# A change to a kernel

A Trainium2 kernel in raw Bass. Each change is traced through the code before it is run; then its result is given, and at the end why.

## The inputs

From the reference program:

~~~python
D_MODEL = 1024
BATCH = 1
SEQ = 512
DEPTH = 2
SWA_Q_HEADS = 8
SWA_KV_HEADS = 2
SWA_HEAD_DIM = 64
WINDOW = 128
ROT_DIM = SWA_HEAD_DIM // 4
ROPE_THETA = 500000.0
GDN_HEADS = 4
GDN_HEAD_DIM = 128
CONV_K = 4
GDN_CHUNK = 64
RET_HEADS = 4
RET_QK_DIM = 256
RET_V_DIM = 512
RET_CHUNK = 128
XPOS_THETA = 10000.0
N_GROUPS = 4
EXPERTS_PER_GROUP = 8
N_EXPERTS = N_GROUPS * EXPERTS_PER_GROUP
TOP_K = 2
D_EXPERT = 512
MOE_BLOCK = 128
EPS = 1e-6
SWA_Q_W = SWA_Q_HEADS * SWA_HEAD_DIM
SWA_KV_W = SWA_KV_HEADS * SWA_HEAD_DIM
GDN_W = GDN_HEADS * GDN_HEAD_DIM
EVEN_SPLITS = (SWA_Q_W, SWA_KV_W, SWA_KV_W, 3 * GDN_W, GDN_W, GDN_HEADS, GDN_HEADS)
EVEN_IN = SWA_Q_W + 2 * SWA_KV_W + 4 * GDN_W + 2 * GDN_HEADS
EVEN_MIX = SWA_Q_W + GDN_W
RET_QK_W = RET_HEADS * RET_QK_DIM
RET_V_W = RET_HEADS * RET_V_DIM
ODD_SPLITS = (RET_QK_W, RET_QK_W, RET_V_W, RET_V_W)
ODD_IN = 2 * RET_QK_W + 2 * RET_V_W
ODD_MIX = RET_V_W
kernel_name = 'hybrid_swa_gdn_retention_hmoe'
def setup_inputs(seed: int = 0) -> dict:
    key = jax.random.key(seed)
    ks = jax.random.split(key, 24)
    f32 = jnp.float32
    n_even = (DEPTH + 1) // 2
    n_odd = DEPTH // 2
    def normal(k, shape, scale):
        return jax.random.normal(k, shape, f32) * scale
    def gain(k, shape):
        return 1.0 + 0.02 * jax.random.normal(k, shape, f32)
    dt = jnp.exp(jax.random.uniform(ks[5], (n_even, GDN_HEADS), f32, np.log(1e-3), np.log(1e-1)))
    return {
        'x': normal(ks[0], (BATCH, SEQ, D_MODEL), 1.0),
        'ln_mix_even': gain(ks[1], (n_even, D_MODEL)),
        'w_in_even': normal(ks[2], (n_even, D_MODEL, EVEN_IN), D_MODEL ** -0.5),
        'conv_w_even': normal(ks[3], (n_even, CONV_K, 3 * GDN_W), CONV_K ** -0.5),
        'a_log_even': jnp.log(jax.random.uniform(ks[4], (n_even, GDN_HEADS), f32, 1.0, 16.0)),
        'dt_bias_even': dt + jnp.log(-jnp.expm1(-dt)),
        'q_gain_even': gain(ks[6], (n_even, SWA_HEAD_DIM)),
        'k_gain_even': gain(ks[7], (n_even, SWA_HEAD_DIM)),
        'sinks_even': normal(ks[8], (n_even, SWA_Q_HEADS), 1.0),
        'gdn_gain_even': gain(ks[9], (n_even, GDN_HEAD_DIM)),
        'w_out_even': normal(ks[10], (n_even, EVEN_MIX, D_MODEL), EVEN_MIX ** -0.5),
        'ln_mix_odd': gain(ks[11], (n_odd, D_MODEL)),
        'w_in_odd': normal(ks[12], (n_odd, D_MODEL, ODD_IN), D_MODEL ** -0.5),
        'w_out_odd': normal(ks[13], (n_odd, ODD_MIX, D_MODEL), ODD_MIX ** -0.5),
        'ln_ffn': gain(ks[14], (DEPTH, D_MODEL)),
        'w_router_group': normal(ks[15], (DEPTH, D_MODEL, N_GROUPS), D_MODEL ** -0.5),
        'b_router_group': normal(ks[16], (DEPTH, N_GROUPS), 0.01),
        'w_router_expert': normal(ks[17], (DEPTH, D_MODEL, N_EXPERTS), D_MODEL ** -0.5),
        'b_router_expert': normal(ks[18], (DEPTH, N_EXPERTS), 0.01),
        'w_gate': normal(ks[19], (DEPTH, N_EXPERTS, D_MODEL, D_EXPERT), D_MODEL ** -0.5),
        'w_up': normal(ks[20], (DEPTH, N_EXPERTS, D_MODEL, D_EXPERT), D_MODEL ** -0.5),
        'w_down': normal(ks[21], (DEPTH, N_EXPERTS, D_EXPERT, D_MODEL), D_EXPERT ** -0.5),
    }
def setup_inputs(seed=0):
    import zlib
    import numpy as np
    out = dict(_drawn_inputs(seed))
    spreads = {}
    factors = {'k_gain_even': 2.751}
    for name, (base, spread) in spreads.items():
        noise = np.random.default_rng([zlib.crc32(name.encode()), seed]).standard_normal(out[name].shape)
        drawn = base * np.exp(spread * noise) if base else spread * noise
        out[name] = jnp.asarray(drawn.astype(out[name].dtype))
    for name, factor in factors.items():
        out[name] = (out[name] * factor).astype(out[name].dtype)
    return out
~~~

## The kernel

This version passes the check below. Parts that the changes do not touch are left out, as marked.

~~~python
from contextlib import ExitStack
import numpy as np
import concourse.bass as bass
from concourse import mybir
F32 = mybir.dt.float32
F32R = mybir.dt.float32r
I32 = mybir.dt.int32
ALU = mybir.AluOpType
ACT = mybir.ActivationFunctionType
AX = mybir.AxisListType.X
P = 128
D = 1024
SEQ = 512
NT = SEQ // P
KT = D // P
# ... lines 16 to 23 left out
RH, RQ, RV = 4, 256, 512
# ... lines 25 to 27 left out
def constants():
    i = np.arange(P)
    same = (i[:, None] // CH) == (i[None, :] // CH)
    even = {
        "ident": np.eye(P),
        "ones": np.ones((P, P)),
        "before": i[:, None] < i[None, :],
        "cum": same & (i[:, None] <= i[None, :]),
        "chunk": same,
        "strict": same & (i[:, None] > i[None, :]),
        "inclT": same & (i[:, None] <= i[None, :]),
    }
    for lv in range(LEVELS):
        b = 1 << lv
        even[f"level{lv}"] = ((i[:, None] // (2 * b)) == (i[None, :] // (2 * b))) & \
            ((i[:, None] // b) % 2 == 1) & ((i[None, :] // b) % 2 == 0)
    q, k = i[:, None], np.arange(2 * P)[None, :] - P
    even["window"] = np.where((q - k >= 0) & (q - k < P), 0.0, -BIG)
    half = ADH // 8
    inv = (np.float32(1.0) / np.float32(500000.0) ** (np.arange(half, dtype=np.float32) * np.float32(2.0) / np.float32(16))).astype(np.float32)
    ang = (np.arange(SEQ, dtype=np.float32)[:, None] * inv[None, :]).astype(np.float32)
    ang = ang.reshape(NT, P, half).transpose(1, 0, 2).reshape(P, NT * half).astype(np.float64)
    even["rcos"], even["rsin"] = np.cos(ang), np.sin(ang)
    even["slot"] = np.broadcast_to(np.arange(SLOTS), (P, SLOTS))
    even["first"] = np.broadcast_to(16 - np.arange(EPG), (P, EPG))
    odd = {}
    freq = (np.float32(1.0) / np.float32(10000.0) ** np.linspace(0.0, 1.0, RQ // 2, dtype=np.float32)).astype(np.float32)
    ang = (np.arange(SEQ, dtype=np.float32)[None, :] * freq[:, None]).astype(np.float32).astype(np.float64)
    odd["xcos"], odd["xsin"] = np.cos(ang), np.sin(ang)
# ... lines 57 to 67 stand in the diff
        at[name] = (n, n + a.shape[1])
        n += a.shape[1]
    return at, n
def program(nc, x, ln_mix_even, w_in_even, conv_w_even, a_log_even, dt_bias_even, q_gain_even, k_gain_even,
# ... lines 72 to 78 stand in the diff
    ctx = ExitStack()
    with ctx:
        def sb(name, shape, dt=F32):
            return ctx.enter_context(nc.sbuf_tensor(name, shape, dt))
        def sem(name):
            return ctx.enter_context(nc.semaphore(name))
# ... lines 85 to 90 left out
        XN, XN_r = sb_twin("XN", [P, NT, D])
        HT, HT_r = sb_twin("HT", [P, KT, SEQ])
# ... lines 93 to 97 left out
        WR = sb("WR", [P, KT, NR])
        br = sb("br", [P, NR])
        SCR_N = 12600
        CO_AT = SCR_N - n_odd
        SCR, SCR_r = sb_twin("SCR", [P, SCR_N])
        PARAMS = 16 * 7
        PB = [ctx.enter_context(nc.psum_tensor(f"bank{i}", [P, 512], F32)) for i in range(8)]
# ... lines 105 to 107 left out
        ident, ones = const("ident"), const("ones")
        HTU = ring_r[:, 1, :].rearrange("p (k n) -> p k n", k=KT)
        HTU0 = ring_r[:, 4, :].rearrange("p (k n) -> p k n", k=KT)
        WU0 = ring_r[:, 5, :]
        WU = [ring_r[:, 5, :], ring_r[:, 0, :]]
        def split_mm(pe, out, lhs, rhs, first, last):
            for i, (a, b) in enumerate(((0, 0), (0, 1), (1, 0))):
                mm = pe.matmul(out, lhs[a], rhs[b], start=(first and i == 0), stop=(last and i == 2))
            return mm
# ... lines 117 to 131 left out
        chunks.append([(lambda s: s[:, 0:KT * 264].rearrange("p (k n) -> p k n", k=KT)[:, :, 0:256], k_rows(w_e, 512, 768)),
                       (lambda s: s[:, 0:KT * 264].rearrange("p (k n) -> p k n", k=KT)[:, :, 256:264], k_rows(w_e, 2816, 2824))])
# ... lines 134 to 179 left out
        resid = sem("resid")
# ... lines 181 to 183 left out
        S = {}
        def sg(name):
            if name not in S:
                S[name] = sem(name)
            return S[name]
        class Steps:
            def __init__(self, eng, s):
                self.eng, self.sem, self.n = eng, s, 0
            def __call__(self, ins):
                ins.then_inc(self.sem, 1)
                self.n += 1
            def wait(self):
                self.eng.wait_ge(self.sem, self.n)
            def then(self, ins):
                self(ins)
                self.wait()
        def alone(eng):
            eng.sem_inc(turns, 1)
        R_EVEN, R_MOE0, R_ODD, R_MOE1 = 8, 12, 12 + 32, 12 + 32 + 4
        TR_OUT = (0, 8, 12, 20, 24)
        def x_wait(eng, ph, t):
            if ph == 0:
                eng.wait_ge(x_in if t < 2 else sg("x_in_late"), 16)
            else:
                eng.wait_ge(resid, [0, 2 * (t + 1), R_EVEN + t + 1, R_ODD - 8 + 2 * (t + 1)][ph])
        def norm_act(act, ph):
            if ph == 1:
                act.wait_ge(sg("m_tr"), 8)
            if ph == 3:
                act.wait_ge(sg("r_tr"), NT * RH)
            for t in range(NT):
                x_wait(act, ph, t)
                act.activation(XN[:, t, :], X[:, t, :], ACT.Square, accum_out=sumsq[:, t:t + 1]).then_inc(ss_done, 1)
        def norm_act_out(act, ph, after=lambda n: None):
            if ph in (0, 2):
                if ph:
                    act.wait_ge(*moe_wait(0, "y", NE))
                for n in range(8):
                    t, kk = n // 2, n % 2
                    act.wait_ge(tr_done, 8 * ph + n + 1)
                    act.copy((HTU if ph else HTU0)[:, 4 * kk:4 * kk + 4, t * P:(t + 1) * P], PB[n % 4][:, :].rearrange("p (k q) -> p k q", k=4)).then_inc(tr_out_a, 1)
                    after(n)
                return
            for n in range(0, 8, 2):
                t, kk = n // 2, n % 2
                act.wait_ge(tr_done, 8 * ph + n + 1)
                act.copy(HT[:, 4 * kk:4 * kk + 4, t * P:(t + 1) * P], PB[n % 4][:, :].rearrange("p (k q) -> p k q", k=4)).then_inc(tr_out_a, 1)
        def norm_pool(pool, ph, step, tiles=range(NT)):
# ... lines 232 to 237 left out
        def gain_pool(pool, ph):
            if ph:
                pool.wait_ge(xn_done, NT * ph)
            pool.dma_start(gainB[:, :], gains[ph].to_broadcast([P, D])).then_inc(gain_in, 16)
# ... lines 242 to 250 left out
        def norm_dve_out(dve, ph):
            if ph in (0, 2):
                for n in range(8):
# ... lines 254 to 256 left out
                    dve.tensor_tensor(HT_r[at], PB[n % 4][:, :].rearrange("p (k q) -> p k q", k=4), (HTU if ph else HTU0)[at].bitcast(F32), ALU.subtract).then_inc(tr_out_d, 1)
# ... lines 258 to 280 left out
        s_ = Carve(SCR, SCR_N)
# ... lines 282 to 314 left out
        def split_kvq_act(act, i):
            c, up, a = kvq_part(i)
            act.wait_ge(w_landed[c], landed(c))
            act.copy(up[:, a], slot_of(c)[:, a]).then_inc(sg("e_upper"), 1)
        def split_kvq_pool(pool):
            for i in range(6):
                c, up, a = kvq_part(i)
                pool.wait_ge(sg("e_upper"), i + 1)
                pool.tensor_tensor(ring_r[:, c, a], slot_of(c)[:, a], up[:, a].bitcast(F32), ALU.subtract).then_inc(sg("e_lower"), 1)
        def gdn_part(a, n):
            return a.rearrange("p (k s n) -> p k s n", k=KT, s=4)[:, :, n % 4, :]
        def split_gdn_act(act, n):
# ... lines 327 to 335 left out
            act.copy(gdn_part(WU0, n), gdn_part(slot_of(c), n)).then_inc(sg("e_upper"), 1)
        def split_gdn_pool(pool, n):
            c = gdn_at[n // 4]
            pool.wait_ge(sg("e_upper"), E_GDN + n + 1)
            pool.tensor_tensor(gdn_part(ring_r[:, c % RING, :], n), gdn_part(slot_of(c), n), gdn_part(WU0, n).bitcast(F32), ALU.subtract).then_inc(sg("e_lower"), 1)
        def oute_part(i):
            return c_oute + i // 4, slice(i % 4 * SLOT // 4, (i % 4 + 1) * SLOT // 4)
        def split_oute_act(act, i):
# ... lines 344 to 346 left out
            act.copy(ring_r[:, 4 + i // 4, a], slot_of(c)[:, a]).then_inc(sg("e_upper"), 1)
        def split_oute_pool(pool):
            for i in range(8):
                c, a = oute_part(i)
                pool.wait_ge(sg("e_upper"), E_OUT + i + 1)
                pool.tensor_tensor(ring_r[:, c % RING, a], slot_of(c)[:, a], ring_r[:, 4 + i // 4, a].bitcast(F32), ALU.subtract).then_inc(sg("e_lower"), 1)
        def attn_pe(pe):
# ... lines 354 to 366 left out
            pe.transpose(PB[2][:, 0:48], cwr[0:48, :], ident[0:48, 0:48]).then_inc(sg("d_cw"), 1)
# ... lines 368 to 374 left out
            for t in range(NT):
# ... lines 376 to 380 left out
                pe.transpose(PB[6][:, t * P:(t + 1) * P], QKv[:, t, 512:640], ident).then_inc(sg("a_qt"), 1)
# ... lines 382 to 417 left out
        def attn_act(act, step):
            for n in range(8):
                t = n % 4
                act.wait_ge(sg("a_proj"), n + 1)
                if n < 4:
                    act.copy(A1[:, t, 512:776], PB[4 + n % 4][:, 0:264]).then_inc(sg("a_proj_out"), 1)
# ... lines 424 to 426 left out
                if n == 3:
# ... lines 428 to 433 left out
                    act.activation(beta.rearrange("p (t h) -> p t h", t=NT), A1[:, :, 772:776], ACT.Exp, scale=-1.0).then_inc(sg("g_by_act"), 1)
# ... lines 435 to 437 left out
            act.activation(sq_tmp, QKv, ACT.Square).then_inc(sg("a_sq"), 1)
            for n in range(5):
                gproj_act(act, n)
            for t in range(NT):
                act.wait_ge(sg("a_qt"), t + 1)
                act.copy(qT[:, :, t * P:(t + 1) * P], PB[2 + t % 2][:, :].rearrange("p (j q) -> p j q", j=4)).then_inc(sg("a_qt_out"), 1)
            act.copy(kT, PB[6][:, :]).then_inc(sg("a_qt_out"), 1)
# ... lines 445 to 447 left out
            for t in range(NT):
                act.wait_ge(sg("a_max"), t + 1)
                w = slice(0, 256) if t else slice(P, 256)
                for h in range(AH):
                    act.activation(SC[:, h, w], SC[:, h, w], ACT.Exp, bias=a_nmax[:, h:h + 1], accum_out=a_sum[:, h:h + 1]).then_inc(sg("a_exp"), 1)
# ... lines 453 to 455 left out
                for hp in range(4):
                    act.wait_ge(sg("a_pt"), 4 * t + hp + 1)
                    o = PT[:, 2 * hp:2 * hp + 2, w]
                    act.copy(o, PB[4 + hp % 2][:, :].rearrange("p (h n) -> p h n", h=2)[:, :, w]).then_inc(sg("a_pt_out"), 1)
# ... lines 460 to 467 left out
        def attn_dve(dve, step):
# ... lines 469 to 477 left out
            dve.tensor_scalar(g_e, g_e, 1.0, None, ALU.add).then_inc(sg("g_by_dve"), 1)
# ... lines 479 to 489 left out
            dve.tensor_reduce(a_ss.rearrange("p (t h) -> p t h", t=NT), sq_tmp.rearrange("p t (h d) -> p t h d", d=ADH), AX, ALU.add).then_inc(sg("a_sums"), 1)
# ... lines 491 to 495 left out
            step.wait()
# ... lines 497 to 507 left out
            step.wait()
# ... lines 509 to 511 left out
            step.wait()
# ... lines 513 to 516 left out
            step.wait()
            dve.tensor_tensor(GL_col, GL_col, G_col, ALU.subtract).then_inc(sg("g_by_dve"), 1)
            for n in range(3):
                gconv_dve(dve, n, step)
            for t in range(NT):
                w = slice(0, 256) if t else slice(P, 256)
                n = 256 if t else P
                for b in range(4):
                    dve.wait_ge(sg("a_scores"), 4 * t + b + 1)
                    dve.scalar_tensor_tensor(SC[:, 2 * b:2 * b + 2, w], PB[b][:, :].rearrange("p (h n) -> p h n", h=2)[:, :, w], ADH ** -0.5,
                                             const("window")[:, None, w].to_broadcast([P, 2, n]), ALU.mult, ALU.add).then_inc(sg("a_masked"), 1)
# ... lines 528 to 531 left out
                step.wait()
# ... lines 533 to 540 left out
                dve.tensor_tensor(XN[:, t, 0:512].rearrange("p (h d) -> p h d", h=AH), PB[6][:, :].rearrange("p (h d) -> p h d", h=AH),
                                  a_rec[:, :, None].to_broadcast([P, AH, ADH]), ALU.mult).then_inc(sg("a_y"), 1)
        t4 = lambda a: a.rearrange("p (t n) -> p t n", t=NT)
        r_ = Carve(ring[:, 0:2, :].rearrange("p a n -> p (a n)"), 2 * SLOT)
        CV = [r_(3 * 512).rearrange("p (s n) -> p s n", s=3) for _ in range(GH)]
# ... lines 546 to 562 left out
        def gproj_act(act, n):
# ... lines 564 to 566 left out
            if s < 3:
# ... lines 568 to 572 left out
                act.copy(xc[:, s, 3:515], g_bank(n)[:, :]).then_inc(sg("d_x"), 1)
            else:
                act.wait_ge(sg("d_z"), h + 1)
                act.activation(zs_at(h), t4(g_bank(n)[:, :]), ACT.Silu).then_inc(sg("d_zs"), 1)
            if n != 4:
                split_gdn_act(act, n + 4)
        def gsilu_act(act, n):
# ... lines 580 to 582 left out
            if s < 3:
                act.wait_ge(sg("d_conv"), 3 * h + s + 1)
                act.activation(CV[h][:, s, :], CV[h][:, s, :], ACT.Silu).then_inc(sg("d_silu"), 1)
        def gconv_dve(dve, n, step):
# ... lines 587 to 595 left out
            dve.scalar_tensor_tensor(o, xc[:, s, 3:515], tap(3), o, ALU.mult, ALU.add).then_inc(sg("d_conv"), 1)
        s_.n = mixed
# ... lines 598 to 725 left out
        def gdn_act(act, step):
# ... lines 727 to 730 left out
            for h in range(GH):
                act.wait_ge(sg("d_silu"), 3 * h + 3)
                set_free(act, h % 2)
                for s in range(2):
                    ins = act.activation(squares_at(h)[s], t4(CV[h][:, s, :]), ACT.Square)
# ... lines 736 to 806 left out
        def gdn_dve(dve, step):
# ... lines 808 to 814 left out
            for pair in pairs:
# ... lines 816 to 851 left out
                    dve.tensor_tensor(H.Tm, bc("ident"), H.Cm, ALU.subtract).then_inc(sg("d_Tm"), 1)
# ... lines 853 to 870 left out
                        dve.tensor_tensor(H.TTm, H.TTm if lv else bc("ident"), t4(H.bank[1 if lv else 0][:, :]), ALU.subtract)\
# ... lines 872 to 886 left out
                for h in pair:
# ... lines 888 to 893 left out
                    dve.tensor_tensor(zs_at(h), H.og, t4(H.bank[0][:, :]), ALU.mult).then_inc(sg("d_y"), 1)
        YTU = SCR_r[:, mixed:mixed + 2 * 2048].rearrange("p (k n) -> p k n", k=KT)
        def oute_pe(pe):
# ... lines 897 to 904 left out
            for n in range(8):
                t, half = n // 2, n % 2
                pe.wait_ge(sg("m_tr_d"), 2 * t + 2)
                if n >= 2:
                    pe.wait_ge(resid, n - 1)
# ... lines 910 to 917 left out
        def oute_act(act):
            for n in range(8):
                t, g = n // 2, n % 2
                act.wait_ge(sg("m_tr"), n + 1)
                act.copy(YTU[:, 4 * g:4 * g + 4, t * P:(t + 1) * P], PB[n % 4][:, :].rearrange("p (k q) -> p k q", k=4)).then_inc(sg("m_tr_a"), 1)
        def oute_dve(dve):
            for n in range(8):
# ... lines 925 to 927 left out
                dve.tensor_tensor(HT_r[at], PB[n % 4][:, :].rearrange("p (k q) -> p k q", k=4), YTU[at].bitcast(F32), ALU.subtract).then_inc(sg("m_tr_d"), 1)
            for n in range(8):
# ... lines 930 to 932 left out
                dve.tensor_tensor(xs, xs, PB[4 + n % 2][:, :], ALU.add).then_inc(resid, 1)
# ... lines 934 to 936 left out
        def r32(a):
            return SCR_r[:, s_.n - a.shape[1]:s_.n]
        PAIRS = NE // 2
        s_.n, s_.size = 0, CO_AT
# ... lines 941 to 987 left out
        def route_pool(pool, l):
# ... lines 989 to 993 left out
            pool.dma_start(br[:, 0:NG], b_router_group[l:l + 1, :].to_broadcast([P, NG])).then_inc(router_in, 16)
            pool.dma_start(br[:, NG:NR], b_router_expert[l:l + 1, :].to_broadcast([P, NE])).then_inc(router_in, 16)
# ... lines 996 to 1025 left out
        def route_dve(dve, l, step):
# ... lines 1027 to 1035 left out
            dve.tensor_tensor(dg, LG[:, :, 0:NG], bt(gmax, NG), ALU.subtract).then_inc(ms("gdiff"), 1)
# ... lines 1037 to 1048 left out
            dve.tensor_tensor(m2, m2, m1, ALU.subtract).then_inc(ms("ediff"), 1)
# ... lines 1050 to 1053 left out
            step.wait()
            dve.tensor_tensor(MM, M1, M2, ALU.add).then_inc(ms("masks"), 1)
# ... lines 1056 to 1080 left out
        def split_tokens_act(act, l):
            act.wait_ge(*moe_wait(l, "logitsT", 1))
            for t in range(NT):
                act.copy(XNU[:, t, :], XN[:, t, :]).then_inc(moe_sem(l, "xn_upper"), 1)
        def split_tokens_pool(pool, l):
            for t in range(NT):
                pool.wait_ge(*moe_wait(l, "xn_upper", t + 1))
                pool.tensor_tensor(XN_r[:, t, :], XN[:, t, :], XNU[:, t, :].bitcast(F32), ALU.subtract).then_inc(moe_sem(l, "xn_lower"), 1)
# ... lines 1089 to 1154 left out
        def experts_pe(pe, l):
# ... lines 1156 to 1158 left out
            def gate(i):
# ... lines 1160 to 1162 left out
                hidden_mm(pe, BG, range(2), w_two(l, 0, KT)).then_inc(ms("gate"), 1)
            def up(i):
                for u in range(2):
                    pe.wait_ge(*w_need(l, 2 + u, i))
                hidden_mm(pe, BU, range(2), w_two(l, 2, KT)).then_inc(ms("up"), 1)
# ... lines 1168 to 1237 left out
            with pe.If(n_most > SLOTS):
                with pe.Fori(1, SEQ // SLOTS) as b:
                    with pe.Fori(0, PAIRS) as i:
                        n = (b - 1) * PAIRS + i
                        def wait(name):
                            pe.wait_ge(*over_wait(l, name, n))
                            alone(pe)
# ... lines 1245 to 1247 left out
                        wait("v_oh")
# ... lines 1249 to 1251 left out
                        wait("v_xg")
# ... lines 1253 to 1255 left out
                        wait("v_xt_out")
                        for q, name in enumerate(("v_g0", "v_g1", "v_u0", "v_u1")):
                            wait_w(q)
                            hidden_mm(pe, (BG, BU)[q // 2], (q % 2,), [w_over(l).rearrange("p (k n) -> p k n", k=KT)] * 2).then_inc(over_done(l, name), 1)
                        wait("v_hh")
                        ht_mm(pe).then_inc(over_done(l, "v_ht"), 1)
                        wait("v_ht_out")
# ... lines 1263 to 1267 left out
                        wait("v_y_lower")
# ... lines 1269 to 1271 left out
                        wait("v_added")
        def experts_act(act, l, step):
# ... lines 1274 to 1276 left out
            def x_gathered(i, half):
                act.wait_ge(*mw("gat", 2 * i + half + 1))
                act.copy(XG[:, half * 512:(half + 1) * 512], BX[half][:, :]).then_inc(ms("xg"), 1)
# ... lines 1280 to 1290 left out
            def pair(i, b):
                more = not is_at(i, last)
                act.wait_ge(*mw("gate", i + 1))
                act.activation(SIL, BG[:, :], ACT.Silu).then_inc(ms("sil"), 1)
# ... lines 1295 to 1297 left out
                act.copy(HHT, BH[:, :]).then_inc(ms("ht_out"), 1)
# ... lines 1299 to 1308 left out
            with act.If(n_most > SLOTS):
                with act.Fori(1, SEQ // SLOTS) as b:
                    with act.Fori(0, PAIRS) as i:
# ... lines 1312 to 1317 left out
                        act.activation(SIL, BG[:, :], ACT.Silu).then_inc(over_done(l, "v_sil"), 1)
                        act.wait_ge(*over_wait(l, "v_ht", n))
                        act.copy(HHT, BH[:, :]).then_inc(over_done(l, "v_ht_out"), 1)
# ... lines 1321 to 1323 left out
        def experts_dve(dve, l, step):
# ... lines 1325 to 1348 left out
            def add(i, m):
# ... lines 1350 to 1352 left out
                dve.tensor_tensor(x_part(m), x_part(m), BC[m % 2][:, :], ALU.add).then_inc(ms("added"), 1)
# ... lines 1354 to 1386 left out
            with dve.If(n_most < SLOTS + 1):
                for m in range(8):
                    add(last, m)
                    if m % 2:
                        dve.wait_ge(*mw("added", 8 * last + m + 1))
                        dve.sem_inc(resid, 1)
                    if m % 2 and l == 0:
                        norm_dve(dve, 2, m // 2 - 1)
            with dve.If(n_most > SLOTS):
# ... lines 1396 to 1398 left out
                with dve.Fori(1, SEQ // SLOTS) as b:
                    dve.tensor_scalar(POSM, POSM, -float(SLOTS), None, ALU.add).then_inc(ms("v_pos"), 1)
                    dve.wait_ge(ms("v_pos"), b)
                    alone(dve)
                    with dve.Fori(0, PAIRS) as i:
# ... lines 1404 to 1418 left out
                        for m in range(8):
                            ins = dve.tensor_tensor(x_part(m), x_part(m), PB[m][:, :], ALU.add)
                        ins.then_inc(over_done(l, "v_added"), 1)
                        dve.wait_ge(*over_wait(l, "v_added", n))
                        alone(dve)
                dve.sem_inc(resid, NT)
# ... lines 1425 to 1441 left out
        def overflow_sp(sp, l):
# ... lines 1443 to 1445 left out
            n_most = sp.value_load(cnt[0:1, 0:1], min_val=0, max_val=SEQ)
            with sp.If(n_most > SLOTS):
                sp.wait_ge(*mw("y", NE))
                with sp.Fori(1, SEQ // SLOTS) as b:
# ... lines 1450 to 1452 left out
                            src = (w_gate[l], w_up[l], w_down[l])[q // 2].rearrange("e (p k) n -> p e (k n)", p=P)[:, bass.ds(2 * i + q % 2, 1), :]
                            sp.dma_start(w_over(l), src.rearrange("p e n -> p (e n)"), max_dma_last_dim=4096).then_inc(ms("v_w"), 16)
                            sp.wait_ge(*over_wait(l, name, n))
                        alone(sp)
        def const_odd_(name):
            a, b = co[name]
# ... lines 1459 to 1472 stand in the diff
            j, c = odd_at[name, h]
            return j, c, (WU[j % 2], ring_r[:, c % RING, :])
        def split_act(act, j):
            c = odd_at[odd_order[j]][1]
            act.wait_ge(w_landed[c % RING], landed(c))
            if j < 2:
# ... lines 1479 to 1481 left out
            for q in range(4):
                at = slice(q * SLOT // 4, (q + 1) * SLOT // 4)
                act.copy(WU[j % 2][:, at], slot_of(c)[:, at]).then_inc(sg("r_upper"), 1)
        def split_pool(pool, j):
            c = odd_at[odd_order[j]][1]
            for q in range(4):
                at = slice(q * SLOT // 4, (q + 1) * SLOT // 4)
                pool.wait_ge(sg("r_upper"), 4 * j + q + 1)
                pool.tensor_tensor(ring_r[:, c % RING, at], slot_of(c)[:, at], WU[j % 2][:, at].bitcast(F32), ALU.subtract).then_inc(sg("r_lower"), 1)
        left = []
        for name, h in odd_order:
            left.append({"qk": ("r_qk", 2 * h + 2), "v": ("r_v", NT * (h + 1)), "z": ("r_z", NT * (h + 1)), "out": ("r_out", 8 * (h + 1))}[name])
        left = [(sg(a), b) for a, b in left]
# ... lines 1495 to 1505 stand in the diff
                        mm = split_mm(pe, PB[2 * s + par][:, :], [a[:, k, s, par:RQ:2] for a in w], (HTU[:, k, :], HT_r[:, k, :]), k == 0, k == KT - 1)
                mm.then_inc(sg("r_qk"), 1)
        def ret_pe(pe):
            ret_qk_pe(pe, 0)
            for h in range(RH):
                j, c, w = odd_chunk("v", h)
                w = [a.rearrange("p (k n) -> p k n", k=KT) for a in w]
                for t in range(NT):
                    if t >= 2:
                        pe.wait_ge(sg("r_v_out"), NT * h + t - 1)
                    elif h:
                        pe.wait_ge(resid, R_MOE0 + 8 * h - 1 + t)
                    for k in range(KT):
                        if t == 0:
                            pe.wait_ge(sg("r_lower"), 4 * j + k // 2 + 1)
# ... lines 1521 to 1614 stand in the diff
            at = lambda name, h: odd_at[name, h][0]
            for h in range(RH):
                split_pool(pool, at("z", h))
                split_pool(pool, at("qk", h + 1) if h < RH - 1 else at("out", h))
                pool.wait_ge(sg("r_o_out"), NT * (h + 1))
                step.then(pool.tensor_scalar(r_rs, r_ss, 1.0 / RV, EPS, ALU.mult, ALU.add))
                pool.tensor_tensor(r_rs, r_rs, mhalf[:, 0:NT], ALU.pow).then_inc(sg("r_rstd"), 1)
                if h < RH - 1:
                    split_pool(pool, at("out", h))
                    split_pool(pool, at("v", h + 1))
        def ret_dve(dve, step):
            dve.wait_ge(odd_in, 16)
            cs, sn = const_odd_("xcos"), const_odd_("xsin")
            def rotate(h, which):
                for s, R in which:
                    dve.wait_ge(sg("r_qk"), 2 * h + s + 1)
                    e_, o_ = PB[2 * s][:, :], PB[2 * s + 1][:, :]
                    step(dve.tensor_tensor(rtmp[0], e_, cs, ALU.mult))
                    step(dve.tensor_tensor(rtmp[1], o_, sn, ALU.mult))
                    step(dve.tensor_tensor(rtmp[2], o_, cs, ALU.mult))
                    step(dve.tensor_tensor(rtmp[3], e_, sn, ALU.mult))
                    step.wait()
                    step(dve.tensor_tensor(R[:, 0, :], rtmp[0], rtmp[1], ALU.subtract))
# ... lines 1638 to 1673 stand in the diff
                    t, half = n // 2, n % 2
                    dve.wait_ge(sg("r_out"), 8 * h + n + 1)
                    xs = X[:, t, half * 512:(half + 1) * 512]
                    dve.wait_ge(resid, R_MOE0 + 8 * h)
                    dve.tensor_tensor(xs, xs, PB[4 + n % 2][:, :], ALU.add).then_inc(resid, 1)
                    if half and h == RH - 1:
# ... lines 1680 to 1694 left out
        for c in range(c_moe[0] + 6 * PAIRS, c_moe[1]):
            if c not in released:
                released[c] = left[-1] if c % RING != 1 else left[odd_at["z", RH - 1][0]]
        stored = sem("stored")
        R_END = (0, R_EVEN, R_MOE0, R_ODD, R_MOE1)[upto]
        block = ctx.enter_context(nc.Block())
        @block.sync
        def _(sp):
# ... lines 1703 to 1728 left out
            for t in range(NT):
                sp.wait_ge(resid, R_END - NT + t + 1 if upto == 4 else R_END)
# ... lines 1731 to 1733 left out
        def _(pool):
# ... lines 1735 to 1758 left out
            if upto > 1:
                norm_pool(pool, 1, step)
                pool.wait_ge(resid, R_EVEN)
# ... lines 1762 to 1778 left out
        def _(act):
# ... lines 1780 to 1800 left out
        def _(dve):
# ... lines 1802 to 1817 left out
        def _(pe):
# ... lines 1819 to 1831 left out
        'sinks_even', 'gdn_gain_even', 'w_out_even', 'ln_mix_odd', 'w_in_odd', 'w_out_odd', 'ln_ffn',
        'w_router_group', 'b_router_group', 'w_router_expert', 'b_router_expert', 'w_gate', 'w_up', 'w_down']
def packed(tables):
    return np.ascontiguousarray(np.concatenate([np.asarray(a, np.float32) for a in tables.values()], axis=1))
def kernel(**inputs):
    import concourse.bacc as bacc
# ... lines 1838 to 1844 stand in the diff
        args.append(nc.dram_tensor(f"in_{name}_dram", a.shape, mybir.dt.from_np(a.dtype), kind="ExternalInput").ap())
    args.append(nc.dram_tensor("out_0_dram", (1, SEQ, D), F32, kind="ExternalOutput").ap())
    program(nc, *args)
    r = run_bass_kernel_spmd(nc, [arrays], core_ids=[0])
    return r.results[0]["out_0_dram"]
~~~

## The check

Each version is built for the chip and then run in the instruction-level simulator with its race detector on. The run must end, and the outputs must be finite and agree with the reference within bounds. A version can fail by a data race, a semaphore race, a deadlock, NaN or inf, wrong values, a read of memory that it has not written, or a refusal by the build. The simulator fills memory that was never written with NaN and refuses most reads of bytes that still belong to an earlier tile.

## Change 1, to the kernel above

~~~diff
--- before.py
+++ after.py
@@ -57,11 +57,9 @@
     lg = np.log(1.0 - 2.0 ** (-5.0 - np.arange(RH)))
     kscale = RQ ** -0.5
     for h in range(RH):
-        rel = i[None, :] - i[:, None]
+        rel = np.arange(SEQ)[None, :] - i[:, None]
         odd[f"decay{h}"] = np.where(rel >= 0, np.exp(np.maximum(rel, 0) * lg[h]), 0.0) * kscale
-        odd[f"xi{h}"] = np.broadcast_to(np.exp((i + 1) * lg[h]), (P, P))
-    odd["zeta"] = np.exp((P - 1 - i)[:, None] * lg[None, :]) * kscale
-    return even, odd, [float(np.exp(P * x)) for x in lg]
+    return even, odd
 def columns(tables):
     at, n = {}, 0
     for name, a in tables.items():
@@ -72,7 +70,7 @@
             sinks_even, gdn_gain_even, w_out_even, ln_mix_odd, w_in_odd, w_out_odd, ln_ffn,
             w_router_group, b_router_group, w_router_expert, b_router_expert, w_gate, w_up, w_down,
             const_even, const_odd, out, upto=4):
-    tab_even, tab_odd, gamma = constants()
+    tab_even, tab_odd = constants()
     ce, n_even = columns(tab_even)
     co, n_odd = columns(tab_odd)
     gains = [ln_mix_even[0:1, :], ln_ffn[0:1, :], ln_mix_odd[0:1, :], ln_ffn[1:2, :]]
@@ -1459,14 +1457,15 @@
             return SCR[:, CO_AT + a:CO_AT + b]
         s_.n = 0
         two = lambda a: a.rearrange("p (m n) -> p m n", m=2)
-        QR, KR, QX, Sr = (two(s_(1024)) for _ in range(4))
-        YTl = SCR_r[:, s_.n - 2048:s_.n].rearrange("p (j n) -> p j n", j=4)
-        ATr = t4(s_(512))
-        KZ = s_(3 * 256).rearrange("p (t m n) -> p t m n", t=3, m=2)
+        QR, KR = (two(s_(1024)) for _ in range(2))
+        by_tile = lambda a: a.rearrange("p (t j q) -> p t j q", t=NT, j=4)
+        OY = t4(s_(2048))
+        YTl = by_tile(SCR_r[:, s_.n - 2048:s_.n])
+        ATr = [s_((NT - kt) * P) for kt in range(NT)]
+        AT_BANK = (PB[0][:, :], PB[6][:, 0:384], PB[7][:, 0:256], PB[7][:, 256:384])
         rtmp = [s_(512) for _ in range(4)]
-        YTr = r32(s_(2048)).rearrange("p (j n) -> p j n", j=4)
+        YTr = by_tile(r32(s_(2048)))
         r_ss, r_rs = s_(NT), s_(NT)
-        rjunk = s_(512)
         VO = XN[:, 0:2, :].rearrange("p a (b n) -> p (a b) n", b=2)
         ZS = XN[:, 2:4, :].rearrange("p a (b n) -> p (a b) n", b=2)
         def odd_chunk(name, h):
@@ -1495,11 +1494,10 @@
         def ret_qk_pe(pe, h):
             j, c, w = odd_chunk("qk", h)
             w = [a.rearrange("p (k s n) -> p k s n", k=KT, s=2) for a in w]
-            if h:
-                pe.wait_ge(sg("r_o_out"), NT * h)
-                pe.wait_ge(sg("r_S"), 6 * h)
             for s in range(2):
                 for par in range(2):
+                    if h:
+                        pe.wait_ge(sg("r_o_out"), NT * (h - 1) + 2 * s + par + 1)
                     for k in range(KT):
                         if s + par == 0:
                             pe.wait_ge(sg("r_lower"), 4 * j + k // 2 + 1)
@@ -1521,94 +1519,101 @@
                         mm = split_mm(pe, PB[4 + t % 2][:, :], [a[:, k, t * P:(t + 1) * P] for a in (HTU, HT_r)], [a[:, k, :] for a in w], k == 0, k == KT - 1)
                     mm.then_inc(sg("r_v"), 1)
                 pe.wait_ge(sg("r_rot"), 2 * h + 2)
+                for kt in range(NT):
+                    for m in range(2):
+                        mm = pe.matmul(AT_BANK[kt], KR[:, m, kt * P:(kt + 1) * P], QR[:, m, kt * P:SEQ], start=(m == 0), stop=(m == 1))
+                    mm.then_inc(sg("r_in"), 1)
+                ret_z_pe(pe, h, 0)
                 for t in range(NT):
-                    for m in range(2):
-                        mm = pe.matmul(PB[0][:, t * P:(t + 1) * P], KR[:, m, t * P:(t + 1) * P], QR[:, m, t * P:(t + 1) * P], start=(m == 0), stop=(m == 1))
-                mm.then_inc(sg("r_in"), 1)
-                for t in range(NT - 1):
-                    for m in range(2):
-                        mm = pe.transpose(PB[6 + t // 2][:, (2 * (t % 2) + m) * P:(2 * (t % 2) + m + 1) * P], KR[:, m, t * P:(t + 1) * P], ident)
-                mm.then_inc(sg("r_kt"), 1)
-                j, c, w = odd_chunk("z", h)
-                w = [a.rearrange("p (k n) -> p k n", k=KT) for a in w]
-                for t in range(NT):
-                    if t < 2:
-                        pe.wait_ge(sg("r_v_out"), NT * h + t + 3)
-                    else:
-                        pe.wait_ge(sg("r_zs"), NT * h + t - 1)
-                    for k in range(KT):
-                        if t == 0:
-                            pe.wait_ge(sg("r_lower"), 4 * j + k // 2 + 1)
-                        mm = split_mm(pe, PB[4 + t % 2][:, :], [a[:, k, t * P:(t + 1) * P] for a in (HTU, HT_r)], [a[:, k, :] for a in w], k == 0, k == KT - 1)
-                    mm.then_inc(sg("r_z"), 1)
-                pe.wait_ge(sg("r_at"), h + 1)
-                pe.wait_ge(sg("r_kz"), h + 1)
-                for t in range(NT):
-                    b = PB[1 + t % 2]
-                    if t >= 2:
-                        pe.wait_ge(sg("r_o_out"), NT * h + t - 1)
-                    mm = pe.matmul(b[:, :], ATr[:, t, :], VO[:, t, :], start=True, stop=(t == 0))
-                    if t:
-                        pe.wait_ge(sg("r_S"), 6 * h + 2 * t)
-                        for m in range(2):
-                            mm = pe.matmul(b[:, :], QX[:, m, t * P:(t + 1) * P], Sr[:, m, :], start=False, stop=(m == 1))
+                    for kt in range(t + 1):
+                        if kt == t:
+                            pe.wait_ge(sg("r_at"), NT * h + kt + 1)
+                        mm = pe.matmul(PB[t][:, :], ATr[kt][:, (t - kt) * P:(t - kt + 1) * P], VO[:, kt, :], start=(kt == 0), stop=(kt == t))
                     mm.then_inc(sg("r_o"), 1)
-                    if t < NT - 1:
-                        for m in range(2):
-                            pe.matmul(PB[(3, 7)[m]][:, :], KZ[:, t, m, :], VO[:, t, :], start=True, stop=True).then_inc(sg("r_su"), 1)
                 if h < RH - 1:
+                    for t in range(1, NT):
+                        ret_z_pe(pe, h, t)
                     ret_qk_pe(pe, h + 1)
-                pe.wait_ge(sg("r_y"), NT * (h + 1))
-                pe.wait_ge(sg("r_S"), 6 * (h + 1))
-                for t in range(NT):
-                    if t >= 2:
-                        pe.wait_ge(sg("r_ytl"), NT * h + t - 1)
-                    for j in range(4):
-                        mm = pe.transpose(PB[6 + t % 2][:, j * P:(j + 1) * P], VO[:, t, j:512:4], ident)
-                    mm.then_inc(sg("r_tr"), 1)
-                i, c, w = odd_chunk("out", h)
-                w = [a.rearrange("p (k n) -> p k n", k=4) for a in w]
-                pe.wait_ge(sg("r_zs"), NT * (h + 1))
-                for n in range(8):
-                    t, half = n // 2, n % 2
-                    pe.wait_ge(sg("r_ytl"), NT * h + t + 1)
-                    if n >= 2:
-                        pe.wait_ge(resid, R_MOE0 + 8 * h + n - 1)
-                    for j in range(4):
-                        if n == 0:
-                            pe.wait_ge(sg("r_lower"), 4 * i + j + 1)
-                        mm = split_mm(pe, PB[4 + n % 2][:, :], [a[:, j, t * P:(t + 1) * P] for a in (YTr, YTl)],
-                                      [a[:, j, half * 512:(half + 1) * 512] for a in w], j == 0, j == 3)
-                    mm.then_inc(sg("r_out"), 1)
+                    for t in range(NT):
+                        ret_yt_pe(pe, h, t)
+                    for n in range(8):
+                        ret_out_pe(pe, h, n)
+                else:
+                    ret_z_pe(pe, h, 1)
+                    ret_z_pe(pe, h, 2)
+                    ret_yt_pe(pe, h, 0)
+                    ret_z_pe(pe, h, 3)
+                    ret_yt_pe(pe, h, 1)
+                    ret_yt_pe(pe, h, 2)
+                    ret_out_pe(pe, h, 0)
+                    ret_out_pe(pe, h, 1)
+                    ret_yt_pe(pe, h, 3)
+                    for n in range(2, 8):
+                        ret_out_pe(pe, h, n)
+        def ret_z_pe(pe, h, t):
+            j, c, w = odd_chunk("z", h)
+            w = [a.rearrange("p (k n) -> p k n", k=KT) for a in w]
+            if t < 2:
+                pe.wait_ge(sg("r_v_out"), NT * h + t + 3)
+            else:
+                pe.wait_ge(sg("r_zs"), NT * h + t - 1)
+            for k in range(KT):
+                if t == 0:
+                    pe.wait_ge(sg("r_lower"), 4 * j + k // 2 + 1)
+                mm = split_mm(pe, PB[4 + t % 2][:, :], [a[:, k, t * P:(t + 1) * P] for a in (HTU, HT_r)], [a[:, k, :] for a in w], k == 0, k == KT - 1)
+            mm.then_inc(sg("r_z"), 1)
+        def ret_yt_pe(pe, h, t):
+            pe.wait_ge(sg("r_y"), NT * h + t + 1)
+            if t < 2:
+                pe.wait_ge(sg("r_at"), NT * (h + 1))
+            else:
+                pe.wait_ge(sg("r_ytl"), NT * h + t - 1)
+            for j in range(4):
+                mm = pe.transpose(PB[6 + t % 2][:, j * P:(j + 1) * P], OY[:, t, j:512:4], ident)
+            mm.then_inc(sg("r_tr"), 1)
+        def ret_out_pe(pe, h, n):
+            i, c, w = odd_chunk("out", h)
+            w = [a.rearrange("p (k n) -> p k n", k=4) for a in w]
+            t, half = n // 2, n % 2
+            if n < 2:
+                pe.wait_ge(sg("r_zs"), NT * h + n + 3)
+            else:
+                pe.wait_ge(resid, R_MOE0 + 8 * h + n - 1)
+            pe.wait_ge(sg("r_ytl"), NT * h + t + 1)
+            for j in range(4):
+                if n == 0:
+                    pe.wait_ge(sg("r_lower"), 4 * i + j + 1)
+                mm = split_mm(pe, PB[4 + n % 2][:, :], [a[:, t, j, :] for a in (YTr, YTl)],
+                              [a[:, j, half * 512:(half + 1) * 512] for a in w], j == 0, j == 3)
+            mm.then_inc(sg("r_out"), 1)
         def ret_act(act, step):
             act.wait_ge(odd_in, 16)
             at = lambda name, h: odd_at[name, h][0]
+            def z_out(h, t):
+                act.wait_ge(sg("r_z"), NT * h + t + 1)
+                act.activation(ZS[:, t, :], PB[4 + t % 2][:, :], ACT.Silu).then_inc(sg("r_zs"), 1)
+            def yt_out(h, t):
+                act.wait_ge(sg("r_tr"), NT * h + t + 1)
+                act.copy(YTr[:, t], PB[6 + t % 2][:, :].rearrange("p (j q) -> p j q", j=4)).then_inc(sg("r_yt"), 1)
             for h in range(RH):
                 split_act(act, at("z", h))
                 for t in range(NT):
                     act.wait_ge(sg("r_v"), NT * h + t + 1)
                     act.copy(VO[:, t, :], PB[4 + t % 2][:, :]).then_inc(sg("r_v_out"), 1)
-                act.wait_ge(sg("r_kt"), h + 1)
-                for t in range(NT - 1):
-                    ins = act.activation(KZ[:, t, :, :], PB[6 + t // 2][:, (t % 2) * 256:(t % 2) * 256 + 256].rearrange("p (m n) -> p m n", m=2), ACT.Copy,
-                                         scale=const_odd_("zeta")[:, h:h + 1])
-                    if t == NT - 2:
-                        ins.then_inc(sg("r_kz"), 1)
+                z_out(h, 0)
                 split_act(act, at("qk", h + 1) if h < RH - 1 else at("out", h))
                 for t in range(NT):
-                    act.wait_ge(sg("r_z"), NT * h + t + 1)
-                    act.activation(ZS[:, t, :], PB[4 + t % 2][:, :], ACT.Silu).then_inc(sg("r_zs"), 1)
-                for t in range(NT):
                     act.wait_ge(sg("r_o"), NT * h + t + 1)
-                    step.then(act.activation(rjunk, PB[1 + t % 2][:, :], ACT.Square, accum_out=r_ss[:, t:t + 1]))
-                    if t < NT - 1:
-                        act.wait_ge(sg("r_su"), 6 * h + 2 * t + 2)
-                    act.copy(VO[:, t, :], PB[1 + t % 2][:, :]).then_inc(sg("r_o_out"), 1)
+                    step.then(act.activation(OY[:, t, :], PB[t][:, :], ACT.Square, accum_out=r_ss[:, t:t + 1]))
+                    act.copy(OY[:, t, :], PB[t][:, :]).then_inc(sg("r_o_out"), 1)
+                for t in range(1, NT):
+                    z_out(h, t)
+                    if h == RH - 1 and t == 2:
+                        yt_out(h, 0)
                 if h < RH - 1:
                     split_act(act, at("out", h))
-                for t in range(NT):
-                    act.wait_ge(sg("r_tr"), NT * h + t + 1)
-                    act.copy(YTr[:, :, t * P:(t + 1) * P], PB[6 + t % 2][:, :].rearrange("p (j q) -> p j q", j=4)).then_inc(sg("r_yt"), 1)
+                for t in range(NT) if h < RH - 1 else range(1, NT):
+                    yt_out(h, t)
                 if h < RH - 1:
                     split_act(act, at("v", h + 1))
         def ret_pool(pool, step):
@@ -1638,36 +1643,25 @@
                     dve.tensor_tensor(R[:, 1, :], rtmp[2], rtmp[3], ALU.add).then_inc(sg("r_rot"), 1)
                     step.wait()
                     dve.wait_ge(sg("r_rot"), 2 * h + s + 1)
+            def yt_lower(h, t):
+                dve.wait_ge(sg("r_yt"), NT * h + t + 1)
+                dve.tensor_tensor(YTl[:, t], PB[6 + t % 2][:, :].rearrange("p (j q) -> p j q", j=4), YTr[:, t].bitcast(F32), ALU.subtract).then_inc(sg("r_ytl"), 1)
             both = ((0, QR), (1, KR))
             rotate(0, both)
             for h in range(RH):
-                for m in range(2):
-                    step(dve.tensor_tensor(t4(QX[:, m, :]), t4(QR[:, m, :]), const_odd_(f"xi{h}")[:, None, :].to_broadcast([P, NT, P]), ALU.mult))
-                dve.wait_ge(sg("r_in"), h + 1)
-                step.wait()
-                dve.tensor_tensor(ATr, t4(PB[0][:, :]), const_odd_(f"decay{h}")[:, None, :].to_broadcast([P, NT, P]), ALU.mult).then_inc(sg("r_at"), 1)
-                for t in range(NT - 1):
-                    for m in range(2):
-                        dve.wait_ge(sg("r_su"), 6 * h + 2 * t + m + 1)
-                        b = PB[(3, 7)[m]][:, :]
-                        if t:
-                            dve.wait_ge(sg("r_S"), 6 * h + 2 * (t - 1) + m + 1)
-                            dve.wait_ge(sg("r_o"), NT * h + t + 1)
-                            ins = dve.scalar_tensor_tensor(Sr[:, m, :], Sr[:, m, :], gamma[h], b, ALU.mult, ALU.add)
-                        else:
-                            ins = dve.tensor_copy(Sr[:, m, :], b)
-                        ins.then_inc(sg("r_S"), 1)
+                for kt in range(NT):
+                    dve.wait_ge(sg("r_in"), NT * h + (kt + 1 if kt < 2 else NT))
+                    dve.tensor_tensor(ATr[kt], AT_BANK[kt], const_odd_(f"decay{h}")[:, 0:(NT - kt) * P], ALU.mult).then_inc(sg("r_at"), 1)
                 dve.wait_ge(sg("r_rstd"), h + 1)
-                dve.wait_ge(sg("r_zs"), NT * (h + 1))
                 for t in range(NT):
-                    dve.scalar_tensor_tensor(VO[:, t, :], VO[:, t, :], r_rs[:, t:t + 1], ZS[:, t, :], ALU.mult, ALU.mult).then_inc(sg("r_y"), 1)
+                    dve.wait_ge(sg("r_zs"), NT * h + t + 1)
+                    dve.scalar_tensor_tensor(OY[:, t, :], OY[:, t, :], r_rs[:, t:t + 1], ZS[:, t, :], ALU.mult, ALU.mult).then_inc(sg("r_y"), 1)
+                    if h == RH - 1 and t == 2:
+                        yt_lower(h, 0)
                 if h < RH - 1:
-                    dve.wait_ge(sg("r_o"), NT * (h + 1))
                     rotate(h + 1, both[0:1])
-                for t in range(NT):
-                    dve.wait_ge(sg("r_yt"), NT * h + t + 1)
-                    b = (slice(None), slice(None), slice(t * P, (t + 1) * P))
-                    dve.tensor_tensor(YTl[b], PB[6 + t % 2][:, :].rearrange("p (j q) -> p j q", j=4), YTr[b].bitcast(F32), ALU.subtract).then_inc(sg("r_ytl"), 1)
+                for t in range(NT) if h < RH - 1 else range(1, NT):
+                    yt_lower(h, t)
                 if h < RH - 1:
                     rotate(h + 1, both[1:2])
                 for n in range(8):
@@ -1838,7 +1832,7 @@
     from concourse.bass_utils import run_bass_kernel_spmd
     nc = bacc.Bacc("TRN2", target_bir_lowering=False, num_devices=1)
     arrays, args = {}, []
-    tab_even, tab_odd, _ = constants()
+    tab_even, tab_odd = constants()
     for name, a in [(n, inputs[n]) for n in _INS] + [("const_even", packed(tab_even)), ("const_odd", packed(tab_odd))]:
         a = np.ascontiguousarray(a)
         arrays[f"in_{name}_dram"] = a
~~~

### Trace

1. Hunks in order.
 - `constants()`: `decay{h}` widens from 128 to SEQ=512 columns; `xi{h}`, `zeta` and gamma go.
 - `program` and `kernel` unpack two values.
 - Carve: QX, Sr, KZ and rjunk go; OY (2048, sharing bytes with YTl), ATr as four pieces, AT_BANK on banks 0, 6 and 7; YTr and YTl become tile-major.
 - `ret_qk_pe`: the wait becomes a per-bank wait on `r_o_out`.
 - `ret_pe`: scores for every key tile, z tile 0, outputs in banks 0..3, then the remaining z, next qk, transposes and out. The state path (`r_kt`, `r_kz`, `r_su`, `r_S`) goes.
 - `ret_act`: the z evacuation is split around the o evacuation, and o goes to OY instead of VO.
 - `ret_dve`: four ATr products, y in OY, `yt_lower`.

2. Constants. The columns were 512+512+4*(128+128)+4 = 2052 and become 1024+4*512 = 3072, so CO_AT moves from 12600-2052 = 10548 to 9528. Retention carve: QR and KR 2048, OY to 4096, ATr 512+384+256+128 = 1280 to 5376, rtmp to 7424, YTr to 9472, r_ss and r_rs to 9480. That fits with 48 floats left. The MoE carve also has `s_.size = CO_AT`, and its lines (941 to 987) are left out, as is the load of const_odd; nothing printed decides either.

3. Mathematics. ATr[kt] holds keys of tile kt against queries from kt*128 on, so `decay[:, 0:(NT-kt)*P]` has rel = q-k measured from the same key tile, masked below 0. Output tile t takes slice (t-kt)*128 of ATr[kt], summed over kt=0..t. This equals the chunked form, with kscale kept. The smallest factor is about e^-16, which is finite. No value fault.

4. Are the score banks legal and free? kt=0 writes 512 columns of bank 0; kt=1 writes 384 of bank 6; kt=2 takes bank 7 columns 0:256 and kt=3 columns 256:384. The start of kt=3 clears bits of bank 7 after kt=2 has finished, so no sum is lost. DVE reads kt=2 only at `r_in` NT*h+4, when PE has left bank 7. Bank 0 was read by rotate, and `r_rot` 2h+2 closes that. Banks 6 and 7 at head h+1: `ret_out_pe` with t=3 waited `r_ytl` NT*h+4, which follows `r_yt`.

5. Output banks. Tile t=0 writes bank 0 after `r_at` NT*h+1, so DVE's read of it is done; banks 1..3 were read by rotate. The next qk into bank 2s+par waits `r_o_out` NT*(h-1)+2s+par+1, which is the act copy of exactly that bank. The removed `r_S` waits protected buffers that no longer exist.

6. What does each output matmul read, and who wrote it? `pe.matmul(PB[t][:, :], ATr[kt][...], VO[:, kt, :], ...)`. ATr[kt] is covered by `r_at`. VO[:, kt, :] is written by `act.copy(VO[:, t, :], PB[4 + t % 2][:, :]).then_inc(sg("r_v_out"), 1)`. PE's waits on `r_v_out` for h=0:
 - v loop: t=2 waits 1; t=3 waits 2.
 - `ret_z_pe(pe, h, 0)`: NT*h+t+3 = 3.
 - o loop: no wait on `r_v_out`.
 So VO[:, 0..2] are covered. The copy of VO[:, 3] raises the count from 3 to 4, and the wait for 4 stands only in `ret_z_pe(pe, h, 1)`, now issued after the o loop.

7. Could another wait cover the fourth copy?
 - `r_at` comes from DVE, which waits only on `r_in`, raised by PE itself; its earlier rotate waits on `r_qk` and its own step. No edge leads from act's fourth copy.
 - `r_lower` for the z chunk comes from Pool, which waits `r_upper`; act issues `split_act(act, at("z", h))` before the VO copies, so those increments precede them.
 - `r_zs` and `r_o_out` of this head are not awaited before o t=3; `z_out(h, 0)` follows the copy on act, but PE waits on its count later.
 - The old code did all four z tiles first, so z t=1 waited for 4 before any o matmul. The move removed that cover.
 Therefore PE's read of VO[:, 3] at t=3, kt=3 is unordered with act's write. At h=1 the counts are 7 against a needed 8; at h=3, 15 against 16. Every head repeats it. The score matmuls and z tile 0 probably give act time enough, so values may be right, but time is not a semaphore edge, and the engines synchronise only through semaphores (the Trainium skill, The Big Picture).

8. Remaining reuse. OY and YTl share tile t: DVE writes YTl[:, t] after `r_yt`, which follows the PE transpose of OY[:, t]. Act's next Square into OY waits `r_o` of head h+1, behind PE's out matmuls of head h. Square and copy to the same OY tile are separated by `step.then`. ZS: z(h+1) on PE follows the waits on `r_y` of head h. QR and KR rewrites follow `r_in` NT*(h+1). r_ss and r_rs chain through `r_rstd`, `r_y` and PE.

9. Last head for a cycle. PE: z1, z2 (`r_zs` 13), yt0 (`r_y` 13), z3 (`r_zs` 14), yt1, yt2 (`r_ytl` 13), out0 (`r_zs` 15), out1 (16), yt3 (`r_ytl` 14). Act: zs 1, zs 2, yt 0, zs 3, yt 1..3. DVE: y0, y1, y2 (`r_zs` 15), lower 0, y3, lower 1..3. Each need is met by an earlier item on the other queue, so no cycle closes. For h<3, DVE's rotate of QR waits for the next qk, which PE issues before the transposes. The out pairs on banks 4 and 5 wait for the z evacuation or `resid`.

10. Weighing. The missing fourth count of `r_v_out` is certain as an absent order in every head, whatever the timing. The MoE carve under the smaller CO_AT is only an unseen possibility. The forecast is that the race detector reports act's write of VO[:, 3, :] against PE's read of it in the o loop, first at head 0.

Verdict before the run: it fails with a data race (chance of passing: 9 in 100).

### Result

The version failed with a data race.

~~~text
RaceCondition: Single-core race (core 0)
READ(XN) without proper synchronization with prior op WRITE(XN) which is Activation instruction #476, but this READ is only synchronized with Activation instructions through #475.
Prior Instruction I-1614 : ACT TensorCopy wait:S[r_v]>=4 out=[dt.float32@XN_set+1536:[[4096, 128], [1, 512]]] in=[dt.float32@bank5_set:[[512, 128], [1, 512]]]  update:S[r_v_out]++1
Current Instruction I-7732 :  PE Matmult wait:S[r_at]>=4 out=[dt.float32@bank3_set:[[512, 128], [1, 512]]] in=[dt.float32@XN_set+1536:[[4096, 128], [1, 512]], dt.float32@SCR_set+5248:[[12600, 128], [1, 128]]] start_tensor_calc=False stop_tensor_calc=True tile_size=(128, 128) tile_position=(0, 0)  update:S[r_o]++1
~~~

## Trying a fix

Steps 6 and 7 found this. Activation #476 is the copy waiting for `r_v` 4; PE's ordering stops at #475. The read is `XN_set+1536`, VO[:, 3], in `bank3` with only `r_at` 4 awaited. A repair can make PE await `r_v_out` NT*h+4 before it.

~~~diff
--- before.py
+++ after.py
@@ -1529,4 +1529,5 @@
                         if kt == t:
                             pe.wait_ge(sg("r_at"), NT * h + kt + 1)
+                            pe.wait_ge(sg("r_v_out"), NT * h + kt + 1)
                         mm = pe.matmul(PB[t][:, :], ATr[kt][:, (t - kt) * P:(t - kt + 1) * P], VO[:, kt, :], start=(kt == 0), stop=(kt == t))
                     mm.then_inc(sg("r_o"), 1)
~~~

Each VO tile is first read at kt == t, and PE now awaits that tile's copy there in every head. The fourth copy needs only `r_v` NT*h+4, which PE raised earlier, so no cycle forms. The added counts use an existing semaphore and no space. The main risk is a second ordering fault hidden behind this one, in a left-out split or routing line; the printed reuses of OY, YTl and the banks appear ordered. Chance of passing: 87 in 100.

The patched version passed the check.

The pass confirms that `r_v_out` was the one missing order the simulator could see; the patched version was not run on a chip. The patch cures the fault. For kt of 0 to 2 the added wait asks for counts that PE already held, so only the one at kt = 3 adds order. It gives up only the unsafe overlap of the fourth copy with the last output matmul. One wait for NT*(h+1) ahead of the loop would also serve.

## Why change 1 failed

The deciding rule is in The Big Picture page of the Trainium skill: engines run in parallel and synchronise only through semaphores. Before the change, z tile 1's wait preceded every output matmul, and so did the removed `r_kz` wait, which ACT satisfied after its four VO copies. A chip has the same unordered read, so a late copy would let the matmul read older contents of XN; whether timing hides it is not run.

The trace in hindsight. The forecast was right, and by the reported cause. Step 6 decided it by its count, and step 7 closed the other routes (`r_at`, `r_lower`, `r_zs`, `r_o_out`). One reason is false: step 5 says that the removed `r_S` waits protected buffers that no longer exist. The one in the output loop at t=3, for `6 * h + 6`, ordered DVE's state reads of bank 3 before the next qk and of bank 7 before the transposes, and the ones in `ret_qk_pe` and before the transposes only repeated that count; both banks are still in use. What is gone is the state reads, so dropping the waits is safe and the step's conclusion stands.

The sums hold when recounted: table columns 2052 and 3072, CO_AT 9528, carve end 9480 with 48 left, ATr[3] at 5376-128 = 5248 as the message prints, and the last head's waits 13, 14, 15, 16. The patched version settles for the simulator the doubt of step 2 about the left-out MoE carve, and the closings of steps 4, 5, 8 and 9. Step 7's remark that time would probably suffice was a guess and remains not run.

To carry over. When a change moves matmuls on one engine ahead of a block holding waits, list each operand of the moved matmuls and recount the highest semaphore value already awaited for its last writer, then look for any other chain of waits that leads from that writer. A wait placed for a PSUM bank may also have been ordering an SBUF read.
